# A change to a kernel

A Trainium2 kernel in raw Bass. Each change is traced through the code before it is run; then its result is given, and at the end why.

## The inputs

From the reference program:

~~~python
D_MODEL = 1024
BATCH = 1
SEQ = 512
DEPTH = 1
DEC_BATCH = 8
DEC_SEQ = 4
PAST_LEN = 4096
PAGE_SIZE = 128
RET_HEADS = 4
RET_QK_DIM = D_MODEL // 8
RET_V_DIM = D_MODEL // 4
RET_CHUNK = 128
RET_THETA = 10000.0
RET_QK = RET_HEADS * RET_QK_DIM
RET_V = RET_HEADS * RET_V_DIM
ATT_GROUPS = ((128, 1), (512, 4), (2048, 16))
N_GROUPS = 3
ATT_HEADS = 4
ATT_HEAD_DIM = 64
ROPE_DIM = ATT_HEAD_DIM // 4
ROPE_THETA = 500000.0
BAND_BLOCK = 128
ATT_W = N_GROUPS * ATT_HEADS * ATT_HEAD_DIM
ATT_OUT = ATT_HEADS * ATT_HEAD_DIM
D_FF = 2816
CONV_W = 3
EPS = 1e-6
IN_WIDTHS = (RET_QK, RET_QK, RET_V, RET_V, ATT_W, ATT_W, ATT_W, D_MODEL, D_MODEL)
D_IN = 2 * RET_QK + 2 * RET_V + 3 * ATT_W + 2 * D_MODEL
kernel_name = 'hybrid_retention_dilated_attn_convffn_step'
F32 = jnp.float32
_drawn_inputs = setup_inputs
def setup_inputs(seed: int = 0) -> dict:
    key = jax.random.key(seed)
    ks = jax.random.split(key, 24)
    nrm = jax.random.normal
    L = DEPTH
    def gain(k):
        return 1.0 + 0.02 * nrm(k, (L, D_MODEL), F32)
    def win_len(w):
        return min(w, PAST_LEN)
    return {
        'x_prompt': nrm(ks[0], (BATCH, SEQ, D_MODEL), F32),
        'x_sample': nrm(ks[1], (DEC_BATCH, DEC_SEQ, D_MODEL), F32),
        'cache_kv_g0': nrm(ks[2], (L, DEC_BATCH, win_len(ATT_GROUPS[0][0]), 2, ATT_HEADS, ATT_HEAD_DIM), F32),
        'cache_kv_g1': nrm(ks[3], (L, DEC_BATCH, win_len(ATT_GROUPS[1][0]), 2, ATT_HEADS, ATT_HEAD_DIM), F32),
        'cache_kv_g2': nrm(ks[4], (L, DEC_BATCH, win_len(ATT_GROUPS[2][0]), 2, ATT_HEADS, ATT_HEAD_DIM), F32),
        'state_ret': 0.5 * nrm(ks[5], (L, DEC_BATCH, RET_HEADS, RET_QK_DIM, RET_V_DIM), F32),
        'state_conv': nrm(ks[6], (L, DEC_BATCH, CONV_W - 1, 2 * D_FF), F32),
        'norm_mix_pre': gain(ks[7]),
        'w_in': nrm(ks[8], (L, D_MODEL, D_IN), F32) * D_MODEL ** -0.5,
        'w_branch_ret': nrm(ks[9], (L, RET_V, D_MODEL), F32) * RET_V ** -0.5,
        'w_branch_attn': nrm(ks[10], (L, ATT_OUT, D_MODEL), F32) * ATT_OUT ** -0.5,
        'w_out': nrm(ks[11], (L, D_MODEL, D_MODEL), F32) * D_MODEL ** -0.5,
        'norm_mix_post': gain(ks[12]),
        'norm_ffn_pre': gain(ks[13]),
        'w_ffn_up': nrm(ks[14], (L, D_MODEL, 2 * D_FF), F32) * D_MODEL ** -0.5,
        'conv_w': nrm(ks[15], (L, CONV_W, 2 * D_FF), F32) * CONV_W ** -0.5,
        'conv_b': 0.02 * nrm(ks[16], (L, 2 * D_FF), F32),
        'w_ffn_down': nrm(ks[17], (L, D_FF, D_MODEL), F32) * D_FF ** -0.5,
        'norm_ffn_post': gain(ks[18]),
    }
def setup_inputs(seed=0):
    import zlib
    import numpy as np
    out = dict(_drawn_inputs(seed))
    spreads = {}
    factors = {'norm_mix_post': 3.51, 'norm_ffn_pre': 2.754, 'conv_b': 3.427, 'norm_ffn_post': 5.004}
    for name, (base, spread) in spreads.items():
        noise = np.random.default_rng([zlib.crc32(name.encode()), seed]).standard_normal(out[name].shape)
        drawn = base * np.exp(spread * noise) if base else spread * noise
        out[name] = __import__('jax').numpy.asarray(drawn.astype(out[name].dtype))
    for name, factor in factors.items():
        out[name] = (out[name] * factor).astype(out[name].dtype)
    return out
~~~

## The kernel

This version passes the check below. Parts that the changes do not touch are left out, as marked.

~~~python
import itertools
import math
from contextlib import ExitStack
import numpy as np
import concourse.bass as bass
from concourse import mybir
D = 1024
KT = D // 128
SEQ = 512
NB = 8
DT = 4
TS = NB * DT
NTOK = SEQ + TS
HALF = NTOK // 2
TILES = 5
PAST = 4096
RH, DK, DV, CHUNK = 4, 128, 256, 128
# ... lines 18 to 20 left out
FT = DFF // 128
# ... lines 22 to 24 left out
S_RET, S_ATT, S_RG, S_GB, S_GA = 0, 16, 34, 42, 58
BA_SLOTS = (S_GA + 7, S_GA + 9)
GA_SLOTS = (*range(S_GA, S_GA + 7), S_GA + 8)
S_OUT = S_GA + 10
S_UP = S_OUT + 8
S_DN = S_UP + 2 * FT
NSLOT = S_DN + FT
BA_W = 256
BLOCKS = ([(S_RET + 4 * n, 4, 2, 512) for n in range(4)] + [(S_ATT + 4 * n, 4, 2, 512) for n in range(4)]
          + [(S_ATT + 16, 2, 4, 256)]
# ... lines 35 to 43 stand in the diff
    return 128 if i < 4 else TS
def cols(i):
    return slice(128 * i, 128 * i + rows(i))
def band_blocks(qb):
    return range(max(qb - 1, 0), qb + 1)
def score_width(qb):
    return 64 * (qb + 1) + 128 * len(band_blocks(qb))
MASK_AT = tuple(sum(score_width(q) for q in range(qb)) for qb in range(5))
# ... lines 52 to 57 left out
def psum_uses():
    order = []
    for i in range(TILES):
        for half in range(2):
# ... lines 62 to 85 left out
        for half in range(2):
            order.append((("h2", i, half), 5 + (2 * p + half) % 3))
    order += [(("cv", j), 5 + j) for j in range(3)]
    seen, out = {}, {}
    for key, bank in order:
        out[key] = (bank, seen.get(bank, 0))
        seen[bank] = seen.get(bank, 0) + 1
    return out
USES = psum_uses()
# ... lines 95 to 107 left out
def constant_tables():
# ... lines 109 to 129 left out
    for qb in range(4):
        key, tile = np.arange(32 * (qb + 1))[None] % 32, np.arange(32 * (qb + 1))[None] // 32
        past = (tile < qb) | (key <= q)
        masks += [np.where(past, 0.0, NEG), np.where(past & ((q - key) % 4 == 0), 0.0, NEG)]
        at_ = 4 * q + r
# ... lines 135 to 161 left out
GAMMA_CHUNK = [float(x) for x in np.exp(log_decay() * CHUNK)]
GAMMA_STEP = [float(x) for x in np.exp(log_decay() * DT)]
def build_layer(nc, a, o):
    F, R = mybir.dt.float32, mybir.dt.float32r
# ... lines 166 to 168 left out
    def sb(name, at, shape, dt=F):
        return nc.alloc_sbuf_tensor_at(name, shape, dt, offset=base + 4 * at)
# ... lines 171 to 188 left out
    ss_n, rt_n, rs_n = (col(90 + 15 * k, 15) for k in range(3))
    eps = col(135, 1)
    ss_h = col(136, 5)
    assert CR_N <= 2304
    X = (STAT + 144 + 7) // 8 * 8
    ATT = X + 17168
    SCR = ATT + 10368
# ... lines 196 to 253 left out
    kvv = [sb(f"kvv{n}", place, [128, 3, DT, 256]) for n, place in enumerate((ATT, X + 4352, V0 + 4352, ATT + 6528))]
    kvw = [sb(f"kvw{b}", SCR + 3840 + 256 * b if b < 6 else X + 8288 + 256 * (b - 6), [128, 256]) for b in range(NB)]
    assert SCR + 3840 + 6 * 256 <= SCR + 5376 and X + 7808 + NG * 160 <= X + 8288 and X + 8800 <= V0
    srow = sb("srow", X + 7808, [128, NG, 160])
    at = SCR
# ... lines 259 to 261 left out
    qbd = [sb(f"qbd{g}", place, [128, 2, 128]) for g, place in enumerate((8704, 8960, V0 + 7424))]
# ... lines 263 to 265 left out
    aosf = sb("aosf", at, [128, 2, 32]); at += 64
    assert at <= SCR + 3840
    MT = ATT
    mTh = sb("mTh", MT, [128, KT, NTOK], R)
    mTl = sb("mTl", MT + 4352, [128, KT, NTOK], R)
    mTs = sb("mTs", MT + 8704, [128, KT, TS])
    mtmp = sb("mtmp", SCR, [128, 3, NTOK])
    xo = sb("xo", X, [128, TILES, D])
# ... lines 274 to 280 stand in the diff
    apart_hi = {S_OUT + 4: sb("apart_hi0", ATT + 9216, [128, SLOT], R), S_OUT + 6: sb("apart_hi1", X + 12288, [128, SLOT], R),
                S_OUT + 7: sb("apart_hi2", X + 13312, [128, SLOT], R)}
    apart_lo = {S_OUT + 4: sb("apart_lo0", SCR + 6912, [128, SLOT], R), S_OUT + 6: sb("apart_lo1", X + 14336, [128, SLOT], R),
                S_OUT + 7: sb("apart_lo2", X + 15360, [128, SLOT], R)}
    assert SCR + 6912 + SLOT <= END and ATT + 9216 + SLOT <= SCR
    fTh = sb("fTh", X + 5120, [128, FT * NTOK], R)
    fTl = sb("fTl", X + 17088, [128, FT * NTOK], R)
    fTs = sb("fTs", X + 29056, [128, FT * TS])
# ... lines 289 to 296 left out
    fo = sb("fo", 0, [128, TILES, D])
    gfin = sb("gfin", 5120, [128, D])
    fjunk = sb("fjunk", U0, [128, D])
# ... lines 300 to 310 left out
    P = [ctx.enter_context(nc.psum_tensor(f"bank{n}", [128, 512], F)) for n in range(8)]
    def sem(name):
        return ctx.enter_context(nc.semaphore(name))
    w_raw = [sem(f"w_raw{n}") for n in range(2)]
    w_hi, w_lo, w_used, w_seen = sem("w_hi"), sem("w_lo"), sem("w_used"), sem("w_seen")
    b_full = sem("b_full")
    b_free = [sem(f"b_free{i}") for i in range(TILES)]
# ... lines 318 to 325 left out
    g2_in, gfin_in, cvs_in = sem("g2_in"), sem("gfin_in"), sem("cvs_in")
# ... lines 327 to 346 left out
    q_in = [sem(f"q_in{n}") for n in range(3)]
    s_step, pads_ready, qbd_ready, v_used, s_probs = (sem("s_step"), sem("pads_ready"), sem("qbd_ready"),
                                                     sem("v_used"), sem("s_probs"))
    s_max, s_exp, o_row, os_hi, os_lo = (sem(n) for n in ("s_max", "s_exp", "o_row", "os_hi", "os_lo"))
    branch_done = sem("branch_done")
    mix_sum, mix_hi, mix_lo = sem("mix_sum"), sem("mix_hi"), sem("mix_lo")
    n_sq, n_rt, x2_ready, h_ready = sem("n_sq"), sem("n_rt"), sem("x2_ready"), sem("h_ready")
# ... lines 354 to 360 stand in the diff
    def emptied(eng, key):
        bank, n = USES[key]
        eng.wait_ge(bank_free[bank], n + 1)
    def filled(eng, key):
        bank, n = USES[key]
        eng.wait_ge(bank_full[bank], n + 1)
        return P[bank]
    def w_halves(s):
        if S_OUT <= s < S_OUT + 4:
            return out_split[s - S_OUT][:, 0, :], out_split[s - S_OUT][:, 1, :]
# ... lines 371 to 376 left out
    def turned_views(bi, b, i):
        n = rows(i)
        src = b[:, 0:4 * n].rearrange("p (k n) -> p k n", k=4)
# ... lines 380 to 395 left out
    def _(sp):
# ... lines 397 to 400 left out
        sp.dma_start(gpre[:], a["norm_mix_pre"].broadcast_to([128, D])).then_inc(gpre_in, 16)
# ... lines 402 to 411 left out
        def load(slot):
            for j in range(2):
                sp.wait_ge(w_lo, slot + (j - 1))
                sp.wait_ge(w_seen, slot + (j - 1))
# ... lines 416 to 449 left out
        for p, i in enumerate(LAST_ORDER):
            dst = o["y_prompt"][0, 128 * i:128 * i + 128, :] if i < 4 else o["y_sample"].rearrange("b t d -> (b t) d")
            parts = ((0, 512), (512, 1024)) if p == TILES - 1 else ((0, 1024),)
            for c0, c1 in parts:
                sp.wait_ge(y_ready, 2 * p + c1 // 512)
                sp.dma_start(dst[:, c0:c1], fo[0:rows(i), i, c0:c1]).then_inc(y_out, 16)
        sp.wait_ge(y_out, 16 * (TILES + 1))
    @block.gpsimd
    def _(pool):
        steps = [0]
        def step(ins):
            steps[0] += 1
            ins.then_inc(pool_step, 1)
            pool.wait_ge(pool_step, steps[0])
# ... lines 464 to 480 left out
        def store_prompt(which, g, prompt, signal):
            order = "(p n) h d -> p n (h d)" if which and g else "(n p) h d -> p n (h d)"
            dst = o[f"p_kv_g{g}"][0, 0, :, which].rearrange(order, p=128)
            pool.dma_start(dst, prompt[:, 4 - min(GROUPS[g][0], SEQ) // 128:4]).then_inc(signal, 16)
        pool.wait_ge(w_used, 2)
# ... lines 486 to 643 left out
    def _(act):
        steps = [0]
        def step(ins):
            steps[0] += 1
            ins.then_inc(act_step, 1)
            act.wait_ge(act_step, steps[0])
        def w_split(s):
            act.wait_ge(w_raw[s % 2], 16 * (s // 2 + 1))
            if S_OUT <= s <= S_OUT + 4 or s == S_UP:
                act.wait_ge(w_used, GA_SLOTS[7] + 1)
            elif s == S_OUT + 5:
                act.wait_ge(w_used, BA_SLOTS[1] + 1)
            elif s in (S_OUT + 6, S_OUT + 7):
                act.wait_ge(mix_sum, KT)
            elif s >= 2:
                act.wait_ge(w_used, s - 1)
            nc.scalar.activation(w_halves(s)[0], wraw[:, s % 2, :], ACT.Copy).then_inc(w_hi, 1)
        def split_evac(key, Th, Ts, k0, i):
# ... lines 662 to 665 left out
            ins = nc.scalar.activation(Th[:, k0:k0 + 4, c], src, ACT.Copy)
            if i == 4 and Ts is not None:
                ins = nc.scalar.activation(Ts[:, k0:k0 + 4, :], src, ACT.Copy)
# ... lines 669 to 674 left out
        def sample_rows(b, width, dst, scales):
            quarter = width // 4
            ends, at_ = [], 0
# ... lines 678 to 680 left out
            for j in range(4):
                scale = next(s for end, s in ends if quarter * (j + 1) <= end)
                ins = nc.scalar.activation(dst[:, quarter * j:quarter * j + quarter], b[32 * j:32 * j + TS, 0:quarter],
                                           ACT.Copy, scale=scale)
            return ins
        def evac_block(bi, dst, sample_dst, scales):
            tile_end(bi, 4)
            sample_rows(P[4], BLOCKS[bi][3], sample_dst, scales).then_inc(b_free[4], 1)
            for i in range(4):
                tile_end(bi, i)
                at_ = 0
                for w, scale in scales:
                    ins = nc.scalar.activation(dst(i)[:, at_:at_ + w], P[i][:, at_:at_ + w], ACT.Copy, scale=scale)
                    at_ += w
                ins.then_inc(b_free[i], 1)
        def turn_evac(bi, i):
            b = filled(act, ("t", bi, i))
            for to, of in turned_views(bi, b, i):
                ins = nc.scalar.activation(to, of, ACT.Copy)
# ... lines 700 to 758 left out
        def outputs_evac(c):
# ... lines 760 to 764 left out
            for h in range(RH):
# ... lines 766 to 769 left out
                nc.scalar.activation(rjunk[:], vt[:, c, DV * h:DV * h + DV], ACT.Square,
                                     accum_out=ss_r[:, 4 * c + h:4 * c + h + 1]).then_inc(on_sq, 1)
        def values_hi(h):
# ... lines 773 to 776 left out
            for block_ in (0, 2):
                ins = nc.scalar.activation(vs3[TS * block_:TS * block_ + TS], vs[0:TS, DV * h:DV * h + DV], ACT.Copy)
# ... lines 779 to 783 left out
        def sample_square(h):
            emptied(act, ("Os", h))
            act.wait_ge(on_sq, 5 * h + 4)
            nc.scalar.activation(rjunk[0:TS], vs[0:TS, DV * h:DV * h + DV], ACT.Square,
                                 accum_out=ss_r[0:TS, 16 + h:17 + h]).then_inc(on_sq, 1)
# ... lines 789 to 834 left out
        for s in range(8):
# ... lines 836 to 840 left out
            act.wait_ge(w_used, S_RG + s + 1)
            if s >= 4:
                act.wait_ge(r_lo, s - 3)
            for half in range(2):
                ins = nc.scalar.activation(gt[:, s % 4, HALF * half:HALF * half + HALF], P[2 * (s % 2) + half][:, 0:HALF],
                                           ACT.Tanh, scale=0.5)
            ins.then_inc(e_ready, 1)
# ... lines 848 to 872 left out
        for s in range(16):
# ... lines 874 to 881 left out
            if s % 2 == 0:
                act.wait_ge(w_used, S_GB + s + 1)
# ... lines 884 to 886 left out
                nc.scalar.activation(gexp[:, HALF:NTOK], P[1][:, 0:HALF], ACT.Tanh, scale=0.5).then_inc(a_free[0], 1)
        def sample_exp():
            act.wait_ge(s_max, 1)
            nc.scalar.activation(srow[:], srow[:], ACT.Exp, bias=nm[:, 0:1], accum_out=den[:, 0:1]).then_inc(s_exp, 1)
# ... lines 891 to 912 left out
        def gate_a(n):
            act.wait_ge(w_used, GA_SLOTS[n] + 1)
            p = n % 2
            nc.scalar.activation(sga[:, n, 0:HALF], P[2 * p][:, 0:HALF], ACT.Tanh, scale=0.5)
            nc.scalar.activation(sga[:, n, HALF:NTOK], P[2 * p + 1][:, 0:HALF], ACT.Tanh, scale=0.5).then_inc(a_free[p], 1)
        for n in range(KT - 1):
# ... lines 919 to 924 left out
            w_split(S_GA + n + 2)
# ... lines 926 to 932 left out
        w_split(BA_SLOTS[1])
        mix_high(3)
        w_split(S_OUT)
        gate_a(7)
        mix_high(4)
        w_split(S_OUT + 1)
        mix_high(5)
        mix_high(6)
        w_split(S_OUT + 2)
        mix_high(7)
        w_split(S_OUT + 3)
# ... lines 944 to 973 stand in the diff
            i = NORM_ORDER[p]
            r = rows(i)
            if i < 4:
                tile_end(BLK_OUT + 1, i)
                src = P[i][:, :]
            else:
                b = filled(act, ("os",))
                sample_rows(b, 512, xo[0:TS, 4, 512:1024], ((512, 1.0),)).then_inc(b_free[4], 1)
                act.wait_ge(b_free[4], BLK_OUT + 2)
                act.sem_inc(bank_free[5], 1)
                act.wait_ge(half_bias, 1)
                src = xo[0:r, 4, 512:1024]
            nc.scalar.activation(njunk[0:r, 512:1024], src, ACT.Square, accum_out=ss_n[0:r, i:i + 1]).then_inc(n_sq, 1)
            act.wait_ge(n_sq, ROOTS["m", p])
            nc.scalar.activation(rt_n[0:r, i:i + 1], ss_n[0:r, i:i + 1], ACT.Sqrt, scale=1.0 / D, bias=ss_h[0:r, i:i + 1]
                                 ).then_inc(n_rt, 1)
# ... lines 990 to 996 stand in the diff
                                 ).then_inc(n_rt, 1)
        def hidden_hi(p):
            for half in range(2):
                split_evac(("h2", NORM_ORDER[p], half), T1h, None, 4 * half, NORM_ORDER[p])
# ... lines 1001 to 1016 stand in the diff
        def columns(at, n, j):
            q, t1 = n % 2, 2 * n + j + 1
            act.wait_ge(w_used, at * 2 + (S_UP + t1))
            act.wait_ge(conv_done, at * 2 + t1)
            act.wait_ge(tail_done, at * 2 + t1)
            u_s = ub[:, q, j, 2 + SEQ:].rearrange("p (b t) -> p b t", t=6)
            nc.scalar.activation(ub[:, q, j, 2:258], P[2 * j][:, 0:256], ACT.Copy)
            nc.scalar.activation(u_s[:, :, 2:6], P[2 * j][:, 256:288].rearrange("p (b t) -> p b t", t=4), ACT.Copy)
            nc.scalar.activation(ub[:, q, j, 258:2 + SEQ], P[2 * j + 1][:, 0:256], ACT.Copy).then_inc(u_evac[j], 1)
        def up_split(at, n, j):
            act.wait_ge(w_raw[j], at * 16 + 16 * ((S_UP + 2 * n + 2 + j) // 2 + 1))
# ... lines 1028 to 1031 left out
        def product_hi(at, n):
# ... lines 1033 to 1035 left out
            place = (lambda x, w: bass.ds(x, w)) if not isinstance(at, int) else (lambda x, w: slice(x, x + w))
# ... lines 1037 to 1057 left out
        for s in range(2 * n):
# ... lines 1059 to 1062 left out
            if s == 2 * n - 1:
                tile_end(BLK_DN + 1, 4)
                sample_rows(P[4], 512, fo[0:TS, 4, 512:1024], ((512, 1.0),)).then_inc(b_free[4], 1)
# ... lines 1066 to 1069 left out
    def _(pe):
# ... lines 1071 to 1076 left out
        def turn(key, srcs, n, m=128):
            b, full = open_bank(key)
            for k, src in enumerate(srcs):
                last = nc.tensor.transpose(b[0:m, k * n:(k + 1) * n], src, ident[0:n, 0:n])
            last.then_inc(full, 1)
        def b_block(bi, Th, Tl, Ts, between=None, ready=None, operand=None, opening=None, tail=1, ahead=0):
            first, n, per, w = BLOCKS[bi]
            quarter = w // 4
            def part(i, k, slot, kk):
                st, sp_ = k == 0, k == n * per - 1
                if k == 0:
                    if ready:
                        ready(i)
                    if bi:
                        pe.wait_ge(b_free[i], bi)
# ... lines 1092 to 1096 left out
            def sample_part(s):
# ... lines 1098 to 1101 left out
                if s == 0:
                    if ready:
                        ready(4)
                    if bi:
                        pe.wait_ge(b_free[4], bi)
                made = []
                for kk in range(per):
                    k = s * per + kk
                    for j in range(4):
                        at_ = kk * w + quarter * j
# ... lines 1112 to 1115 left out
            for s in range(n):
# ... lines 1117 to 1119 left out
                if not late:
                    for both in pair:
                        made = sample_part(both)
                    if s % 2 == 0 and s + 2 >= n:
                        made[-1].then_inc(b_full, 1)
# ... lines 1125 to 1139 left out
                if s == n - 1 or late:
                    for i in tiles:
# ... lines 1142 to 1144 left out
                        if s == n - 1 and i != 3:
                            last.then_inc(b_full, 1)
# ... lines 1147 to 1178 left out
        def turn_wide(key, src, i, par):
            for half in range(2):
                turn((key, i, half), [src[0:rows(i), par, 128 * k:128 * k + 128] for k in range(4 * half, 4 * half + 4)],
                     rows(i))
# ... lines 1183 to 1192 left out
        def scores(c):
# ... lines 1194 to 1196 left out
            b, full = open_bank(("S", c))
# ... lines 1198 to 1200 left out
            if c == 0:
                b, full = open_bank(("Ss",))
# ... lines 1203 to 1205 left out
        def outputs(c):
# ... lines 1207 to 1210 left out
            for j in range(2):
                b, full = open_bank(("O", c, j))
# ... lines 1213 to 1219 left out
        def updates(c, j):
            pe.wait_ge(kd_ready, c + 1)
            b, full = open_bank(("U", c, j))
# ... lines 1223 to 1256 left out
        def sample_states(h, pairs):
            for p in pairs:
                b, full = open_bank(("Us", h, p))
# ... lines 1260 to 1313 left out
        def att_turn(n):
            qb = n // 2
            deep = 32 * (qb + 1)
            for e in range(2):
                pe.wait_ge(probs, 2 * n + e + 1)
                b, full = open_bank(("pt", n, e))
                for g in range(2):
                    nc.tensor.transpose(b[0:deep, 128 * g:128 * g + 128], sc[:, e, deep * g:deep * g + deep], ident)
                for k in range(len(band_blocks(qb))):
                    at_ = 2 * deep + 128 * k
                    last = nc.tensor.transpose(b[:, 256 + 128 * k:384 + 128 * k], sc[:, e, at_:at_ + 128], ident)
                last.then_inc(full, 1)
        def att_values(n):
            qb, hp = n // 2, n % 2
            deep = 32 * (qb + 1)
            b, full = open_bank(("o", n))
# ... lines 1330 to 1336 left out
            for g in (1, 2):
                for r in range(4):
                    for e in range(2):
                        h = 256 * g + 64 * (2 * hp + e)
                        at_ = 128 * (g - 1) + 32 * r
# ... lines 1342 to 1348 left out
        for s in range(16):
# ... lines 1350 to 1362 left out
            if s % 2 == 0:
                a_tile(slot, T1h, T1l, KT, 0, middle).then_inc(w_used, 1)
            else:
                a_tile(slot, rTh, rTl, KT, 2, middle).then_inc(w_used, 1)
        def sample_scores():
# ... lines 1368 to 1370 left out
            b, full = open_bank(("sn",))
# ... lines 1372 to 1374 left out
            last.then_inc(full, 1)
# ... lines 1376 to 1379 left out
        def sample_values(e, g):
# ... lines 1381 to 1384 left out
            b, full = P[7], bank_full[7]
# ... lines 1386 to 1392 left out
            else:
# ... lines 1394 to 1396 left out
                for t in range(DT):
                    for q in range(4):
                        bb, n = 2 * q + e, first + q
                        at_ = 32 * (4 * bb + t)
# ... lines 1401 to 1403 left out
            if e == 1 and g == NG - 1:
# ... lines 1405 to 1408 left out
                last.then_inc(full, 1)
# ... lines 1410 to 1419 left out
        for n in range(KT - 1):
# ... lines 1421 to 1426 left out
            a_tile(S_GA + n, T1h, T1l, KT, 2 * (n % 2), (lambda n=n: ga_middle(n))).then_inc(w_used, 1)
            for e, g in {2: ((0, 1),), 3: ((1, 0),), 4: ((1, 1),), 5: ((1, 2),)}.get(n, ()):
                sample_values(e, g)
        def branch(n):
            slot, w0 = BA_SLOTS[n // 4], BA_W * (n % 4)
            pe.wait_ge(w_lo, slot + 1)
            for half in range(2):
                b, full = open_bank(("ba", n, half))
# ... lines 1435 to 1442 left out
                last.then_inc(full, 1)
        def branch_slot_done(n):
            emptied(pe, ("ba", n, 1))
            pe.sem_inc(w_used, 1)
        def out_sample(bi, s, b):
            first, n, per, w = BLOCKS[bi]
            slot, quarter = first + s, w // 4
            pe.wait_ge(w_raw[slot % 2], 16 * (slot // 2 + 1))
            for kk in range(per):
                k = s * per + kk
                for j in range(4):
                    at_ = kk * w + quarter * j
                    last = mm(b[32 * j:32 * j + TS, 0:quarter], mTs[:, k, :], wraw[:, slot % 2, at_:at_ + quarter],
                              start=k == 0, stop=k == n * per - 1)
            return last
        def out_tile(bi, i, s, seen=0, full=False):
            first, n, per, w = BLOCKS[bi]
            hi, lo = w_halves(first + s)
            for kk in range(per):
                k = s * per + kk
                Wh, Wl = hi[:, kk * w:(kk + 1) * w], lo[:, kk * w:(kk + 1) * w]
                one = mm(P[i][:, 0:w], mTh[:, k, cols(i)], Wh, start=k == 0, stop=False)
                if seen and kk == 0:
                    one.then_inc(w_seen, seen)
                if full and kk == 0:
                    one.then_inc(b_full, 1)
                mm(P[i][:, 0:w], mTh[:, k, cols(i)], Wl, start=False, stop=False)
                last = mm(P[i][:, 0:w], mTl[:, k, cols(i)], Wh, start=False, stop=k == n * per - 1)
            return last
        def second_sample(s):
            b, full = P[5], bank_full[5]
            if s == 0:
                open_bank(("os",))
            last = out_sample(BLK_OUT + 1, s, b)
# ... lines 1477 to 1491 stand in the diff
                    else:
                        last.then_inc(w_used, 4)
        def gate_middle():
            branch(2)
            branch(3)
        pe.wait_ge(os_lo, 1)
        branch(0)
# ... lines 1499 to 1501 left out
        a_tile(GA_SLOTS[7], T1h, T1l, KT, 2, gate_middle, closes=1).then_inc(w_used, 1)
# ... lines 1503 to 1506 left out
        for i in range(5):
            pe.wait_ge(b_free[i], BLK_OUT)
        out_step(0)
        branch(6)
        branch(7)
        out_step(1)
        branch_slot_done(7)
# ... lines 1514 to 1537 stand in the diff
        def up_half(j, half):
            at_, width = UP_HALVES[half]
            dst = P[2 * j + half][:, 0:width]
            c = slice(at_, at_ + width)
            for k in range(KT):
                cut = slice(128 * k, 128 * k + 128)
                Wh, Wl = whi[:, j, cut], wlo[:, j, cut]
                mm(dst, Wh, T1h[:, k, c], start=k == 0, stop=False)
                mm(dst, Wh, T1l[:, k, c], start=False, stop=False)
                last = mm(dst, Wl, T1h[:, k, c], start=False, stop=k == KT - 1)
            return last
        def head_ready_for(p):
            for half in range(2):
                emptied(pe, ("h2", NORM_ORDER[p], half))
        head_ready_for(2)
        head_ready_for(1)
        pe.wait_ge(b_free[0], BLK_OUT + 2)
        pe.wait_ge(b_free[2], BLK_OUT + 2)
        pe.wait_ge(w_lo, S_UP + 1)
# ... lines 1557 to 1560 left out
        pe.wait_ge(w_lo, S_UP + 2)
        up_half(1, 0)
        turn_hidden(TILES - 1)
        pe.wait_ge(b_free[1], BLK_OUT + 2)
        pe.wait_ge(b_free[3], BLK_OUT + 2)
        pe.wait_ge(b_free[4], BLK_OUT + 2)
        head_ready_for(TILES - 2)
        head_ready_for(TILES - 1)
        up_half(0, 1).then_inc(w_used, 1)
        up_half(1, 1).then_inc(w_used, 1)
        def up_pair(at, n):
            for j in range(2):
                pe.wait_ge(w_lo, at * 2 + (S_UP + 2 * n + j + 1))
                pe.wait_ge(u_evac[j], at + (n + 1))
                up_half(j, 0)
                up_half(j, 1).then_inc(w_used, 1)
# ... lines 1577 to 1590 left out
        def turn18(s):
            key, at_ = ("cv", s // 4), 128 * (s % 4)
# ... lines 1593 to 1604 left out
    def _(dve):
        v = nc.vector
        steps = [0]
        def step(ins):
            steps[0] += 1
            ins.then_inc(dve_step, 1)
            dve.wait_ge(dve_step, steps[0])
        def w_split(s):
            dve.wait_ge(w_hi, s + 1)
            hi, lo = w_halves(s)
            v.tensor_tensor(lo, wraw[:, s % 2, :], hi.bitcast(F), ALU.subtract).then_inc(w_lo, 1)
# ... lines 1616 to 1623 left out
        def norm_scale(out, x, root, rs, gain):
            step(v.reciprocal(rs, root))
            return v.scalar_tensor_tensor(out, x, rs, gain, ALU.mult, ALU.mult)
        rope_tiles = [0]
        def rope(bi):
            buf = RBk if bi == BLK_RK else RBq
            for i in range(TILES):
                r = rows(i)
                dve.wait_ge(b_free[i], bi + 1)
# ... lines 1633 to 1635 left out
                if bi in (BLK_RQ, BLK_RK):
# ... lines 1637 to 1646 left out
                    v.tensor_tensor(buf[0:r, i, :], ropet[0:r, 0, :], ropet[0:r, 1, :], ALU.add).then_inc(rope_done, 1)
                else:
# ... lines 1649 to 1658 left out
                    v.tensor_tensor(x, tc, tn, ALU.add).then_inc(rope_done, 1)
        dve.wait_ge(gpre_in, 16)
        for i in range(TILES + 1):
            if i < TILES:
# ... lines 1663 to 1666 left out
                norm_scale(xn[0:r, i % 2, :], xin[0:r, i, :], rt_x[0:r, i:i + 1], rs_x[0:r, i:i + 1], gpre[0:r]).then_inc(x_norm, 1)
# ... lines 1668 to 1688 left out
        def state_update(c, j):
            key = ("U", c, j)
            b = filled(dve, key)
            for e in range(2):
                h = 2 * j + e
                src = b[:, DV * e:DV * e + DV]
                if c == 0:
                    ins = v.tensor_copy(state[:, h, :], src)
                else:
                    ins = v.scalar_tensor_tensor(state[:, h, :], state[:, h, :], GAMMA_CHUNK[h], src, ALU.mult, ALU.add)
# ... lines 1699 to 1708 left out
        def scaled_outputs(g):
            for i in range(TILES):
                src = vt[:, i, :] if i < 4 else vs[0:TS, :]
                for h in (2 * g, 2 * g + 1):
                    c = slice(DV * h, DV * h + DV)
                    ins = v.tensor_scalar(src[:, c], src[:, c], rs_r[0:rows(i), 4 * i + h:4 * i + h + 1], None, ALU.mult)
# ... lines 1715 to 1721 left out
        def sample_outputs(h):
# ... lines 1723 to 1727 left out
            for p in range(1, 4):
                ins = v.tensor_tensor(out, b[32 * p:32 * p + TS, 0:DV], out, ALU.add)
# ... lines 1730 to 1732 left out
        def turn_evac(bi, i):
            b = filled(dve, ("t", bi, i))
            for to, of in turned_views(bi, b, i):
                ins = v.tensor_copy(to, of)
# ... lines 1737 to 1788 left out
        for s in range(8):
            w_split(S_RG + s + 2)
            dve.wait_ge(e_ready, s + 1)
            for half in range(2):
                c = slice(HALF * half, HALF * half + HALF)
                ins = v.scalar_tensor_tensor(gt[:, s % 4, c], gt[:, s % 4, c], 1.0, P[2 * (s % 2) + half][:, 0:HALF],
                                             ALU.add, ALU.mult)
            ins.then_inc(a_free[s % 2], 1)
# ... lines 1797 to 1805 left out
        def score_max(n):
# ... lines 1807 to 1810 left out
            for e in range(2):
                key = ("s", n, e)
                b = filled(dve, key)
                v.tensor_tensor_reduce(out=sc[:, e, 0:w], in0=b[:, 0:w], in1=cav("amask")[:, MASK_AT[qb]:MASK_AT[qb] + w],
                                       scale=1.0, scalar=NEG, op0=ALU.add, op1=ALU.max,
                                       accum_out=mx[:, e, 0:1]).then_inc(bank_free[USES[key][0]], 1)
                emptied(dve, key)
                v.tensor_scalar(nm[:, e:e + 1], mx[:, e, 0:1], -1.0, None, ALU.mult).then_inc(maxed, 1)
        def normalise(n):
            w = score_width(n // 2)
            for e in range(2):
                dve.wait_ge(exped, 2 * n + e + 1)
                step(v.reciprocal(rden[:, e:e + 1], den[:, e:e + 1]))
                v.tensor_scalar(sc[:, e, 0:w], sc[:, e, 0:w], rden[:, e:e + 1], None, ALU.mult).then_inc(probs, 1)
# ... lines 1825 to 1836 left out
        for s in range(16):
# ... lines 1838 to 1845 left out
            if s % 2:
                dve.wait_ge(w_used, S_GB + s + 1)
# ... lines 1848 to 1851 left out
        def sample_softmax():
# ... lines 1853 to 1860 left out
            v.tensor_scalar(nm[:, 0:1], rden[:, 0:1], -1.0, None, ALU.mult).then_inc(s_max, 1)
            dve.wait_ge(s_exp, 1)
            step(v.reciprocal(rden[:, 1:2], den[:, 0:1]))
            v.tensor_scalar(srow[:], srow[:], rden[:, 1:2], None, ALU.mult).then_inc(s_probs, 1)
        def sample_own_head():
            b = filled(dve, ("sv",))
            v.tensor_tensor(osel[:], b[:, 0:256].rearrange("p (h d) -> p h d", h=AH),
                            cav("hsel").unsqueeze(2).broadcast_to([128, AH, HD]), ALU.mult).then_inc(bank_free[7], 1)
            emptied(dve, ("sv",))
            v.tensor_reduce(orow[:], osel[:].rearrange("p h d -> p d h"), AX.X, ALU.add).then_inc(o_row, 1)
# ... lines 1871 to 1882 left out
        def mix_low(n):
            p = n % 3
            dve.wait_ge(mix_hi, n + 1)
            v.scalar_tensor_tensor(mTl[:, n, :], mtmp[:, p, :], 0.5, mTh[:, n, :].bitcast(F), ALU.mult, ALU.subtract
                                   ).then_inc(mix_lo, 1)
        def branch_gated(n):
            if n >= 3:
                dve.wait_ge(mix_lo, n - 2)
# ... lines 1891 to 1898 left out
            v.tensor_tensor(mtmp[:, n % 3, :], mtmp[:, n % 3, :], mixr[:, n, :], ALU.add).then_inc(mix_sum, 1)
# ... lines 1900 to 1905 left out
        w_split(BA_SLOTS[1])
        mix_low(2)
        branch_gated(4)
        w_split(S_OUT)
# ... lines 1910 to 1912 left out
        w_split(S_OUT + 1)
        mix_low(5)
        branch_gated(6)
        branch_gated(7)
        mix_low(6)
        w_split(S_OUT + 2)
        mix_low(7)
        w_split(S_OUT + 3)
        def half_means(count):
# ... lines 1922 to 1976 stand in the diff
        dve.sem_inc(f_lo, 1)
        with dve.Fori(0, up_loop) as it:
            for q in range(2):
                for j in range(2):
                    t1 = 2 * q + j + 1
                    dve.wait_ge(w_hi, it * 4 + (S_UP + t1 + 2))
                    v.tensor_tensor(wlo[:, j, :], wraw[:, j, :], whi[:, j, :].bitcast(F), ALU.subtract).then_inc(w_lo, 1)
                    tile = it * 2 + (q + FT * j)
# ... lines 1985 to 1990 left out
                    v.tensor_scalar(cb[:, j, 0:CW], ub[:, q, j, 2:UW], tap(2), tap(3), ALU.mult, ALU.add).then_inc(conv_tap, 1)
                    dve.wait_ge(conv_tap, it * 8 + (2 * t1 - 1))
                    v.scalar_tensor_tensor(cb[:, j, 0:CW], ub[:, q, j, 1:UW - 1], tap(1), cb[:, j, 0:CW], ALU.mult, ALU.add
# ... lines 1994 to 2000 left out
                v.tensor_tensor(cb[:, 0, 0:CW], cb[:, 0, 0:CW], cb[:, 1, 0:CW], ALU.mult).then_inc(f_done, 1)
# ... lines 2002 to 2008 left out
        def conv_rows(j):
            key = ("cv", j)
            b = filled(dve, key)
            at_ = 512 * j
            w = min(512, FT // 2 * 128 - at_)
            v.tensor_copy(cvrow[:, at_:at_ + w], b[:, 0:w]).then_inc(bank_free[USES[key][0]], 1)
        first, n = BLOCKS[BLK_DN][:2]
        for s in range(2 * n):
# ... lines 2017 to 2022 left out
            if 0 <= s - (2 * n - 1 - TILES) < TILES:
                i = s - (2 * n - 1 - TILES)
                dve.wait_ge(half_sq, 2 * TILES)
                dve.wait_ge(gfin_in, 16)
                step(v.tensor_tensor(fo[0:rows(i), i, 0:512], fo[0:rows(i), i, 0:512], gfin[0:rows(i), 0:512], ALU.mult))
        for p, i in enumerate(LAST_ORDER):
            r = rows(i)
            rs = rs_n[0:r, 10 + i:11 + i]
# ... lines 2031 to 2035 left out
            for half in range(2):
                c = slice(512 * half, 512 * half + 512)
                v.scalar_tensor_tensor(fo[0:r, i, c], fo[0:r, i, c], rs, xo[0:r, i, c], ALU.mult, ALU.add).then_inc(y_ready, 1)
# ... lines 2039 to 2089 left out
~~~

## The check

Each version is built for the chip and then run in the instruction-level simulator with its race detector on. The run must end, and the outputs must be finite and agree with the reference within bounds. A version can fail by a data race, a semaphore race, a deadlock, NaN or inf, wrong values, a read of memory that it has not written, or a refusal by the build. The simulator fills memory that was never written with NaN and refuses most reads of bytes that still belong to an earlier tile.

## Change 1, to the kernel above

~~~diff
--- before.py
+++ after.py
@@ -35,9 +35,9 @@
           + [(S_OUT + 4 * n, 4, 2, 512) for n in range(2)] + [(S_DN + 11 * n, 11, 2, 512) for n in range(2)])
 BLK_RQ, BLK_RK, BLK_RV, BLK_AQ, BLK_AQK, BLK_AK, BLK_AV, BLK_AV2, BLK_OUT, BLK_DN = 0, 1, 2, 4, 5, 6, 7, 8, 9, 11
 ROPE_BLOCKS = (BLK_RQ, BLK_RK, BLK_AQ, BLK_AQK, BLK_AK)
-NORM_ORDER = (4, 0, 1, 2, 3)
+NORM_ORDER = (0, 4, 1, 2, 3)
 LAST_ORDER = (4, 0, 1, 2, 3)
-ROOTS = {key: n + 1 for n, key in enumerate((("m", 0), ("m", 1), ("h", 0), ("h", 1), ("m", 2), ("h", 2), ("m", 3), ("h", 3), ("m", 4), ("h", 4)))}
+ROOTS = {key: n + 1 for n, key in enumerate((("m", 0), ("m", 1), ("h", 0), ("m", 2), ("h", 1), ("h", 2), ("m", 3), ("h", 3), ("m", 4), ("h", 4)))}
 HEAD_COLS = {0: slice(0, 128), 1: slice(128, 256), 4: slice(256, 288), 2: slice(288, 416), 3: slice(416, 544)}
 UP_HALVES = ((0, 288), (288, 256))
 def rows(i):
@@ -274,7 +274,7 @@
     xr = sb("xr", X + 5120, [128, TILES, D])
     gpost = sb("gpost", X + 10240, [128, D])
     gffn = sb("gffn", X + 11264, [128, D])
-    tmpn = sb("tmpn", SCR + 1200, [128, 2, D])
+    qjunk = sb("qjunk", SCR + 1200, [128, 3, 512])
     hn = sb("hn", SCR + 3248, [128, 2, D])
     njunk = sb("njunk", SCR + 5296, [128, D])
     out_split = [sb(f"out_split{n}", 2 * SLOT * n, [128, 2, SLOT], R) for n in range(4)]
@@ -354,7 +354,7 @@
     u_evac = [sem(f"u_evac{n}") for n in range(2)]
     conv_done, tail_done, head_ready, conv_tap = sem("conv_done"), sem("tail_done"), sem("head_ready"), sem("conv_tap")
     gelu_done, f_done, f_hi, f_lo = sem("gelu_done"), sem("f_done"), sem("f_hi"), sem("f_lo")
-    half_sq, half_bias, x_scaled = sem("half_sq"), sem("half_bias"), sem("x_scaled")
+    half_sq, half_bias, x_gain, x_half = sem("half_sq"), sem("half_bias"), sem("x_gain"), sem("x_half")
     y_sq, y_rt, y_ready = sem("y_sq"), sem("y_rt"), sem("y_ready")
     y_out = sem("y_out")
     cv_out = sem("cv_out")
@@ -944,30 +944,24 @@
         def out_evac(i):
             tile_end(BLK_OUT, i)
             nc.scalar.activation(xo[:, i, 0:512], P[i][:, :], ACT.Copy).then_inc(b_free[i], 1)
-        def half_square(i):
+        def half_square(i, at_):
             r = rows(i)
             act.wait_ge(b_free[i], BLK_OUT + 1)
-            nc.scalar.activation(njunk[0:r, 0:512], xo[0:r, i, 0:512], ACT.Square, accum_out=ss_h[0:r, i:i + 1]
+            nc.scalar.activation(njunk[0:r, at_:at_ + 512], xo[0:r, i, 0:512], ACT.Square, accum_out=ss_h[0:r, i:i + 1]
                                  ).then_inc(half_sq, 1)
         w_split(S_OUT + 4)
         tile_end(BLK_OUT, 4)
         sample_rows(P[4], 512, xo[0:TS, 4, 0:512], ((512, 1.0),)).then_inc(b_free[4], 1)
         w_split(S_OUT + 5)
         out_evac(0)
-        out_evac(1)
         w_split(S_OUT + 6)
         out_evac(2)
-        out_evac(3)
-        half_square(4)
-        act.wait_ge(half_sq, 1)
-        half_square(0)
+        half_square(4, 0)
+        half_square(0, 512)
         w_split(S_OUT + 7)
-        for i in (1, 2, 3):
-            act.wait_ge(half_sq, i + 1)
-            half_square(i)
+        w_split(S_UP)
         act.wait_ge(half_sq, TILES)
         step(nc.scalar.activation(njunk[:, 0:1], eps[:, 0:1], ACT.Sqrt))
-        w_split(S_UP)
         for j in range(2):
             act.sem_inc(u_evac[j], 1)
         def mixed_root(p):
@@ -990,7 +984,7 @@
         def hidden_root(p):
             i = NORM_ORDER[p]
             r = rows(i)
-            act.wait_ge(x2_ready, p + 1)
+            act.wait_ge(x2_ready, 2 * p + 2)
             nc.scalar.activation(njunk[0:r], xo[0:r, i, :], ACT.Square, accum_out=ss_n[0:r, 5 + i:6 + i]).then_inc(n_sq, 1)
             act.wait_ge(n_sq, ROOTS["h", p])
             nc.scalar.activation(rt_n[0:r, 5 + i:6 + i], ss_n[0:r, 5 + i:6 + i], ACT.Sqrt, scale=1.0 / D, bias=eps[0:r, 0:1]
@@ -1001,16 +995,16 @@
         mixed_root(0)
         mixed_root(1)
         hidden_root(0)
+        mixed_root(2)
         hidden_root(1)
-        mixed_root(2)
         hidden_hi(0)
         hidden_root(2)
         hidden_hi(1)
         mixed_root(3)
+        w_split(S_UP + 1)
         hidden_hi(2)
         hidden_root(3)
         mixed_root(4)
-        w_split(S_UP + 1)
         hidden_hi(3)
         hidden_root(4)
         hidden_hi(4)
@@ -1477,15 +1471,18 @@
             last.then_inc(full if s == 3 else w_seen, 1)
         def out_step(s):
             pe.wait_ge(mix_lo, 2 * s + 2)
-            last = out_sample(BLK_OUT, s, P[4])
-            last.then_inc(b_full if s == 3 else w_seen, 1)
-            if s == 3:
+            if s < 3:
+                out_sample(BLK_OUT, s, P[4]).then_inc(w_seen, 1)
+            else:
                 second_sample(0)
             pe.wait_ge(w_lo, S_OUT + s + 1)
             for i in range(4):
-                if s == 3 and i == 3:
+                if s == 2 and i == 1:
+                    pe.wait_ge(mix_lo, KT)
+                    out_sample(BLK_OUT, 3, P[4]).then_inc(b_full, 1)
+                if s == 3 and i == 1:
                     second_sample(1)
-                last = out_tile(BLK_OUT, i, s, seen=1 if s == 3 and i == 0 else 0)
+                last = out_tile(BLK_OUT, i, s, seen=1 if s == 2 and i == 1 else 0)
                 if s == 3:
                     if i < 3:
                         last.then_inc(b_full, 1)
@@ -1514,24 +1511,27 @@
         out_step(2)
         out_step(3)
         def turn_hidden(p):
-            pe.wait_ge(h_ready, p + 1)
-            turn_wide("h2", hn, NORM_ORDER[p], p % 2)
+            i = NORM_ORDER[p]
+            for half in range(2):
+                pe.wait_ge(h_ready, 2 * p + half + 1)
+                turn(("h2", i, half), [hn[0:rows(i), p % 2, 128 * k:128 * k + 128] for k in range(4 * half, 4 * half + 4)],
+                     rows(i))
         def out_rows(p, turned):
             i = NORM_ORDER[p]
             pe.wait_ge(b_free[i], BLK_OUT + 1)
             for s in range(4):
-                if p == 1:
+                if p == 0:
+                    if s in (1, 3):
+                        second_sample(2 + s // 2)
                     pe.wait_ge(w_lo, S_OUT + 4 + s + 1)
-                if p == 1 and s < 2:
-                    second_sample(2 + s)
                 if s in turned:
                     turn_hidden(turned[s])
-                last = out_tile(BLK_OUT + 1, i, s, full=p == 1 and s == 0, seen=1 + S_DN - S_UP if p == 1 and s == 1 else 0)
+                last = out_tile(BLK_OUT + 1, i, s, full=p == 0 and s == 0, seen=1 + S_DN - S_UP if p == 0 and s == 3 else 0)
             if i == 3:
                 last.then_inc(w_used, 4)
             else:
                 last.then_inc(b_full, 1)
-        out_rows(1, {})
+        out_rows(0, {})
         out_rows(2, {})
         out_rows(3, {1: 0, 3: 1})
         out_rows(4, {2: 2})
@@ -1922,55 +1922,89 @@
             dve.wait_ge(half_sq, count)
             v.tensor_scalar(ss_h[:, 0:4], ss_h[:, 0:4], 1.0 / D, EPS, ALU.mult, ALU.add)
             v.tensor_scalar(ss_h[0:TS, 4:5], ss_h[0:TS, 4:5], 1.0 / D, EPS, ALU.mult, ALU.add).then_inc(half_bias, 1)
-        def scaled(out, x, i, at_, gain, signal):
+        def out_evac(i):
+            if i < 3:
+                dve.wait_ge(b_full, 4 * BLK_OUT + 2 + i)
+            else:
+                dve.wait_ge(w_used, S_OUT + 4)
+            v.tensor_copy(xo[:, i, 0:512], P[i][:, :]).then_inc(b_free[i], 1)
+        def half_square(i):
+            dve.wait_ge(b_free[i], BLK_OUT + 1)
+            v.scalar_tensor_tensor(qjunk[:, i - 1, :], xo[:, i, 0:512], 1.0, xo[:, i, 0:512], ALU.mult, ALU.mult,
+                                   accum_out=ss_h[:, i:i + 1]).then_inc(half_sq, 1)
+        def first_gain(i):
             r = rows(i)
-            rs = rs_n[0:r, at_ + i:at_ + i + 1]
-            step(v.reciprocal(rs, rt_n[0:r, at_ + i:at_ + i + 1]))
-            src = P[i][:, :] if i < 4 else x[0:r, 4, 512:1024]
-            ins = v.scalar_tensor_tensor(out[0:r, 512:1024], src, rs, gain[0:r, 512:1024], ALU.mult, ALU.mult)
-            if i < 4:
-                ins.then_inc(b_free[i], 1)
-            v.scalar_tensor_tensor(out[0:r, 0:512], x[0:r, i, 0:512], rs, gain[0:r, 0:512], ALU.mult, ALU.mult
-                                   ).then_inc(signal, 1)
-        for s in range(S_OUT + 4, S_UP):
-            w_split(s)
-        half_means(TILES)
-        w_split(S_UP)
-        dve.wait_ge(g2_in, 32)
+            v.tensor_tensor(xo[0:r, i, 0:512], xo[0:r, i, 0:512], gpost[0:r, 0:512], ALU.mult).then_inc(x_gain, 1)
+        def second_gain(p):
+            i = NORM_ORDER[p]
+            r = rows(i)
+            dve.wait_ge(n_sq, ROOTS["m", p])
+            src = P[i][:, :] if i < 4 else xo[0:r, 4, 512:1024]
+            v.tensor_tensor(xo[0:r, i, 512:1024], src, gpost[0:r, 512:1024], ALU.mult).then_inc(b_free[i] if i < 4 else x_gain, 1)
         def mixed(p):
             i = NORM_ORDER[p]
             r = rows(i)
+            rs = rs_n[0:r, i:i + 1]
             dve.wait_ge(n_rt, ROOTS["m", p])
-            scaled(tmpn[:, p % 2, :], xo, i, 0, gpost, x_scaled)
+            step(v.reciprocal(rs, rt_n[0:r, i:i + 1]))
             dve.wait_ge(x_again[i], 16)
-            dve.wait_ge(x_scaled, p + 1)
-            v.tensor_tensor(xo[0:r, i, :], tmpn[0:r, p % 2, :], xr[0:r, i, :], ALU.add).then_inc(x2_ready, 1)
-        def hidden(p):
+            if i < 4:
+                dve.wait_ge(b_free[i], BLK_OUT + 2)
+            dve.wait_ge(x_gain, (1, 4, 4, 6, 6)[p])
+            for half in range(2):
+                c = slice(512 * half, 512 * half + 512)
+                v.scalar_tensor_tensor(xo[0:r, i, c], xo[0:r, i, c], rs, xr[0:r, i, c], ALU.mult, ALU.add).then_inc(x2_ready, 1)
+        def hidden_scale(p):
             i = NORM_ORDER[p]
             r = rows(i)
+            rs = rs_n[0:r, 5 + i:6 + i]
             dve.wait_ge(n_rt, ROOTS["h", p])
+            step(v.reciprocal(rs, rt_n[0:r, 5 + i:6 + i]))
             if p >= 2:
                 filled(dve, ("h2", NORM_ORDER[p - 2], 1))
-            norm_scale(hn[0:r, p % 2, :], xo[0:r, i, :], rt_n[0:r, 5 + i:6 + i], rs_n[0:r, 5 + i:6 + i], gffn[0:r]
-                       ).then_inc(h_ready, 1)
+            for half in range(2):
+                c = slice(512 * half, 512 * half + 512)
+                v.scalar_tensor_tensor(hn[0:r, p % 2, c], xo[0:r, i, c], rs, gffn[0:r, c], ALU.mult, ALU.mult).then_inc(h_ready, 1)
         def hidden_lo(p):
             for half in range(2):
                 split_evac(("h2", NORM_ORDER[p], half), T1h, T1l, 4 * half, NORM_ORDER[p])
+        w_split(S_OUT + 4)
+        w_split(S_OUT + 5)
+        out_evac(1)
+        w_split(S_OUT + 6)
+        out_evac(3)
+        for i in (1, 2, 3):
+            half_square(i)
+        w_split(S_OUT + 7)
+        half_means(TILES)
+        dve.wait_ge(half_bias, 1)
+        dve.wait_ge(g2_in, 32)
+        w_split(S_UP)
+        first_gain(0)
+        first_gain(4)
+        second_gain(0)
+        first_gain(1)
         mixed(0)
+        second_gain(1)
         mixed(1)
-        hidden(0)
-        hidden(1)
+        hidden_scale(0)
+        second_gain(2)
+        hidden_scale(1)
         mixed(2)
         hidden_lo(0)
-        hidden(2)
+        first_gain(2)
+        first_gain(3)
         hidden_lo(1)
+        hidden_scale(2)
+        second_gain(3)
         mixed(3)
         hidden_lo(2)
-        hidden(3)
+        w_split(S_UP + 1)
+        hidden_scale(3)
+        second_gain(4)
         mixed(4)
-        w_split(S_UP + 1)
         hidden_lo(3)
-        hidden(4)
+        hidden_scale(4)
         hidden_lo(4)
         dve.wait_ge(convp_in, 16)
         dve.sem_inc(conv_done, 4)
~~~

### Trace

1. Hunks in order.
   - `NORM_ORDER` becomes (0, 4, 1, 2, 3) and `ROOTS` is renumbered (`n_sq`, `n_rt` targets).
   - `tmpn` goes; `qjunk` [128, 3, 512] arrives at SCR+1200.
   - `x_scaled` is replaced by `x_gain` and `x_half`.
   - ACT: `half_square` takes an offset in `njunk`, only tiles 4 and 0 stay there, `w_split(S_UP)` moves up, `hidden_root` waits `2 * p + 2`, and the call order changes.
   - PE: the sample product for slot S_OUT+3 moves into `out_step(2)`, `second_sample` calls move, `turn_hidden` waits per half, and `out_rows(0, {})` replaces `out_rows(1, {})`.
   - DVE: evacuates tiles 1 and 3, squares tiles 1 to 3, applies gains in place in `xo`, and adds in two halves.

2. Does `ROOTS` agree with the ACT order? The calls run m0, m1, h0, m2, h1, h2, m3, h3, m4, h4. The dictionary gives 1 to 10 in exactly that order. Each root adds one to `n_sq` and one to `n_rt`, so the numbers hold.

3. `qjunk` takes 1536 words, SCR+1200 to SCR+2736, below `hn` at SCR+3248. It overlaps `mtmp` (SCR to SCR+1632). The last `mtmp` readers are ACT `mix_high(7)` and DVE `mix_low(7)`. The latter waits `mix_hi` 8, and the first of the squares on DVE waits `b_free[1]`, raised by DVE's own `out_evac(1)`, which comes after `mix_low(7)`, so the bytes are free. The operands of `half_square` on DVE are all SBUF fp32, which is legal. `x_half` has no printed user.

4. Does `w_seen` still add up on PE? `out_step(0..2)` give three increments. At s=2, i=1, `out_sample(BLK_OUT, 3, P[4])` is followed by a tile whose first matmul adds `seen=1`. The Trainium skill's TensorE page states that matmuls complete in program order, so that increment covers the raw reads of slot S_OUT+3. `second_sample(0)`, (1) and (2) give S_OUT+5 to S_OUT+7, and tile 0 at s=3 adds the rest after `second_sample(3)`. The total is unchanged.

5. Can the early sample product block? It needs `mix_lo` 8 and the raw slot S_OUT+3. `mix_low(7)` needs branch 7, which PE finished before `out_step(1)`. The load needs `w_lo` and `w_seen` at S_OUT+2, both reached without `out_step(2)` finishing. There is no cycle.

6. `b_full` for block 9: the sample gives 37, tiles 0, 1, 2 give 38, 39, 40. DVE `out_evac(1)` waits 4*9+2+1 = 39; `out_evac(3)` waits `w_used` S_OUT+4. For block 10, `full=p == 0 and s == 0` gives 41 and the end of tile 0 gives 42. The increments remain in PE order.

7. `x_gain`: `first_gain(0)` 1, `first_gain(4)` 2, `first_gain(1)` 3, `second_gain(1)` for tile 4 gives 4, `first_gain(2)` 5, `first_gain(3)` 6. The waits (1, 4, 4, 6, 6) cover tiles 0, 4, 1, 2, 3. The second halves for i < 4 are covered by `b_free[i]` at BLK_OUT+2. `x2_ready` gains two per p, so `2 * p + 2` matches, and `h_ready` waits `2 * p + half + 1` match too.

8. Could DVE and ACT clash on `xo` or on a bank? `second_gain(p)` waits `n_sq` at `ROOTS["m", p]`, so ACT's square of P[i] has ended, and for tile 4 the square of `xo[0:r, 4, 512:1024]` has ended before the in-place product. `first_gain(0)` follows `half_means(TILES)`, which waits `half_sq` 5, so ACT's half square of tile 0 is done. Both are ordered.

9. Next the reordered roots. In `mixed_root(p)` the only `act.wait_ge(half_bias, 1)` stands in the `else` branch, for i = 4. With the old order, p = 0 was tile 4, so the first root passed that wait and every later one inherited it. Now `mixed_root(0)` has i = 0 and takes `tile_end(BLK_OUT + 1, i)` and `src = P[i][:, :]` instead. It then issues the Sqrt with `bias=ss_h[0:r, i:i + 1]`, that is `ss_h[:, 0:1]`.

10. Who last writes those bytes? DVE in `half_means`: `v.tensor_scalar(ss_h[:, 0:4], ss_h[:, 0:4], 1.0 / D, EPS, ...)`, with `half_bias` raised by the following instruction. So question: does anything else order ACT's Sqrt after that write?
   - ACT `wait_ge(half_sq, TILES)`: the DVE increments come from `half_square(1..3)`, which precede `half_means`.
   - ACT `w_split(S_UP)`: waits `w_raw` and an old `w_used`; the load behind it needs `w_lo` only up to S_UP-1, again before `half_means`.
   - ACT's end-of-tile-0 wait: PE `out_rows(0, {})` waits `b_free[0]` (raised by ACT itself) and `w_lo` up to S_OUT+8. That last value comes from DVE `w_split(S_OUT + 7)`, the instruction just before `half_means(TILES)`.
   - `second_sample(2)` and (3) wait on raw slots only.
   - `n_sq` 1 is raised by ACT itself.
   The body of `tile_end` is left out, but its printed DVE counterparts wait on PE's counts, and PE learns nothing from DVE later than `w_lo` S_UP.

11. By hand: DVE raises `w_lo` to S_UP. PE may then finish tile 0 at s=3 and raise `b_full` to 42; ACT squares P[0], waits `n_sq` 1 and reads `ss_h[:, 0:1]`. Meanwhile DVE reads and writes the same column in `half_means`. The Trainium skill's architecture overview says that engines run in parallel and synchronise only through semaphores; no semaphore joins these two. Timing probably favours the DVE write, as PE still has a sample slot and a tile piece to run, so the number may come out right, but the pair is unordered.

12. Does `mixed_root(1)` repair it? It waits `half_bias` 1, but only after the read by `mixed_root(0)`. Later reads of columns 4, 1, 2, 3 are ordered by it. Only column 0 is exposed.

13. For the rest, DVE's `second_gain(0)` waits `n_sq` 1, `hidden_scale(0)` waits `n_rt` 3, `mixed_root(2)` needs tile 1 from `out_rows(2, {})`, and `out_rows(3, ...)` turns p=0 and 1 only after both halves of `h_ready`. None of these depends on a later step, so nothing hangs.

14. Weighing: counts, banks and space close. One fault remains and is present on every schedule as a missing edge: ACT's read of `ss_h[:, 0:1]` as bias in `mixed_root(0)` against DVE's write in `half_means`. With the race detector on, the forecast is a reported data race in SBUF.

Verdict before the run: it fails with a data race (chance of passing: 6 in 100).

### Result

The version failed with a data race.

~~~text
RaceCondition: Single-core race (core 0)
READ(stat_57) without proper synchronization with prior op WRITE(stat_57) which is DVE instruction #568, but this READ is only synchronized with DVE instructions through #567.
Prior Instruction I-9193 : DVE TensorScalarPtr wait:S[half_sq]>=5 out=[dt.float32@stat_57_set+136:[[144, 128], [1, 4]]] in=[dt.float32@stat_57_set+136:[[144, 128], [1, 4]], 0.0009765625, 0.000001] op0=AluOpType.mult reverse0=False op1=AluOpType.add reverse1=False apply_transpose=False is_tensor_scalar_addr=False is_scalar_tensor_tensor=False is_tensor_tensor_scan=False negate_second_output=False 
Current Instruction I-1979 : ACT Activation wait:S[n_sq]>=1 out=[dt.float32@stat_57_set+105:[[144, 128], [1, 1]]] in=[dt.float32@stat_57_set+90:[[144, 128], [1, 1]], dt.float32@stat_57_set+136:[[144, 128], [1, 1]], 0.0009765625, 0] func=ActivationFunctionType.Sqrt  update:S[n_rt]++1
~~~

## Trying a fix

Steps 9 and 10 found this fault. ACT's Sqrt I-1979 reads column 136, `ss_h[:, 0:1]`, after only `n_sq` 1. DVE I-9193, instruction #568, writes columns 136 to 139 in `half_means`. Every root of `mixed_root` needs `half_bias`, so the wait belongs outside the tile-4 branch.

~~~diff
--- before.py
+++ after.py
@@ -976,7 +976,7 @@
                 act.wait_ge(b_free[4], BLK_OUT + 2)
                 act.sem_inc(bank_free[5], 1)
-                act.wait_ge(half_bias, 1)
                 src = xo[0:r, 4, 512:1024]
             nc.scalar.activation(njunk[0:r, 512:1024], src, ACT.Square, accum_out=ss_n[0:r, i:i + 1]).then_inc(n_sq, 1)
+            act.wait_ge(half_bias, 1)
             act.wait_ge(n_sq, ROOTS["m", p])
             nc.scalar.activation(rt_n[0:r, i:i + 1], ss_n[0:r, i:i + 1], ACT.Sqrt, scale=1.0 / D, bias=ss_h[0:r, i:i + 1]
~~~

The first Sqrt now follows `half_bias` 1, raised by the DVE instruction after the write of columns 0 to 3. `half_means` needs only `half_sq` 5, whose increments all precede the roots, so no cycle arises. No count or space changes. The remaining risk is a second race behind this one, in the reordered gains, `qjunk` or the moved weight products; the counts of steps 4, 6 and 7 speak against it. Chance of passing: 85 in 100.

The patched version passed the check.

The run confirms the cure: the moved wait adds the missing edge and little order beyond it: `half_bias` is raised by the instruction that writes column 4, so the first Sqrt waits for that write too, and the repeats after the first root pass at once. The patched version was not run on a chip. The change is kept whole. The forecast's "needs only `half_sq` 5" is false: in DVE's queue `half_means` also follows `w_split(S_OUT + 7)`, which waits on `w_hi`. A wait just before `mixed_root(0)` would also serve, but would hold its Square.

## Why change 1 failed

The deciding rule comes from the message and from the Trainium skill's architecture overview: engines synchronise only through semaphores, and unsynchronised access to one memory is a real hazard. Before the change tile 4 came first in `NORM_ORDER`, so its wait also covered the roots behind it in ACT's queue. A chip could be harmed too: an early Sqrt would take the raw sum of squares as its bias. That was not run.

The trace in hindsight. The forecast of a data race was right, and steps 9 and 10 decided it. Step 11, "PE still has a sample slot and a tile piece to run", is not assured: `second_sample(3)` stands before the wait for `w_lo` at S_OUT+8, so only the tile piece is sure to lie behind that wait. Step 13, "only after both halves of `h_ready`", is false: `turn_hidden` waits `2 * p + half + 1`, so the first half turns at 1 for p = 0 and at 3 for p = 1. Steps 9 and 10 touch the left-out `tile_end`; the message settles that it adds no edge to the write. The patched version shows that the counts and wait order of steps 4 to 8 and 13 raise no failure in the simulator.

To carry over. When a processing order is permuted, look for waits that stand in a branch taken by one item only and that later items inherit by queue order, and check that every item now ahead of that one is ordered by some wait before it first touches what they guard.
